# A change to a kernel

A Trainium2 kernel in raw Bass. Each change is traced through the code before it is run; then its result is given, and at the end why.

## The inputs

From the reference program:

~~~python
D_MODEL = 2048
BATCH = 1
SEQ = 256
DEPTH = 1
MLA_HEADS = 16
MLA_QK_DIM = 128
MLA_V_DIM = 128
MLA_Q_RANK = 512
MLA_KV_RANK = 256
IDX_HEADS = 16
IDX_DIM = 64
IDX_TOPK_MAX = 256
Q_BLOCK = 128
GLA_HEADS = 4
GLA_KEY_DIM = D_MODEL // 2
GLA_VAL_DIM = D_MODEL
GLA_GATE_RANK = 16
GLA_GATE_TAU = 16.0
GLA_CHUNK = 64
FFN_HIDDEN = -(-8 * D_MODEL // (3 * 256)) * 256
N_MIXERS = 2
DEEPNORM_ALPHA = (2 * DEPTH) ** 0.25
DEEPNORM_BETA = (8 * DEPTH) ** -0.25
NORM_EPS = 1e-5
kernel_name = "hybrid_dsa_gla_deepnorm"
_drawn_inputs = setup_inputs
def setup_inputs(seed: int = 0) -> dict:
    key = jax.random.key(seed)
    ks = iter(jax.random.split(key, 64))
    def nrm(shape, scale):
        return jax.random.normal(next(ks), shape, jnp.float32) * scale
    def gain(n):
        return 1.0 + nrm((n,), 0.02)
    D, F = D_MODEL, FFN_HIDDEN
    beta = DEEPNORM_BETA
    inp = {"x": nrm((BATCH, SEQ, D), 1.0)}
    inp["l0_w_in"] = nrm((D, MLA_Q_RANK + MLA_KV_RANK + IDX_DIM + IDX_HEADS), D ** -0.5)
    inp["l0_q_norm"] = gain(MLA_Q_RANK)
    inp["l0_kv_norm"] = gain(MLA_KV_RANK)
    inp["l0_w_uq"] = nrm((MLA_Q_RANK, MLA_HEADS * MLA_QK_DIM), MLA_Q_RANK ** -0.5)
    inp["l0_w_qidx"] = nrm((MLA_Q_RANK, IDX_HEADS * IDX_DIM), MLA_Q_RANK ** -0.5)
    inp["l0_w_uk"] = nrm((MLA_HEADS, MLA_QK_DIM, MLA_KV_RANK), MLA_KV_RANK ** -0.5)
    inp["l0_w_uv"] = nrm((MLA_HEADS, MLA_KV_RANK, MLA_V_DIM), MLA_KV_RANK ** -0.5)
    inp["l0_w_out"] = nrm((MLA_HEADS * MLA_V_DIM, D), beta * (MLA_HEADS * MLA_V_DIM) ** -0.5)
    inp["l0_ln1_g"] = gain(D)
    inp["l0_ln1_b"] = nrm((D,), 0.02)
    inp["l0_ffn_gate"] = nrm((D, F), D ** -0.5)
    inp["l0_ffn_up"] = nrm((D, F), D ** -0.5)
    inp["l0_ffn_down"] = nrm((F, D), beta * F ** -0.5)
    inp["l0_ln2_g"] = gain(D)
    inp["l0_ln2_b"] = nrm((D,), 0.02)
    inp["l1_w_in"] = nrm((D, 2 * GLA_KEY_DIM + 2 * GLA_VAL_DIM + GLA_GATE_RANK), D ** -0.5)
    inp["l1_w_gk_up"] = nrm((GLA_GATE_RANK, GLA_KEY_DIM), GLA_GATE_RANK ** -0.5)
    inp["l1_b_gk"] = nrm((GLA_KEY_DIM,), 0.1)
    inp["l1_head_norm"] = gain(GLA_VAL_DIM // GLA_HEADS)
    inp["l1_w_out"] = nrm((GLA_VAL_DIM, D), beta * GLA_VAL_DIM ** -0.5)
    inp["l1_ln1_g"] = gain(D)
    inp["l1_ln1_b"] = nrm((D,), 0.02)
    inp["l1_ffn_gate"] = nrm((D, F), D ** -0.5)
    inp["l1_ffn_up"] = nrm((D, F), D ** -0.5)
    inp["l1_ffn_down"] = nrm((F, D), beta * F ** -0.5)
    inp["l1_ln2_g"] = gain(D)
    inp["l1_ln2_b"] = nrm((D,), 0.02)
    return inp
def setup_inputs(seed=0):
    import zlib
    import numpy as np
    out = dict(_drawn_inputs(seed))
    spreads = {}
    factors = {'l0_q_norm': 5.219,
     'l0_kv_norm': 8.0,
     'l0_ln1_g': 2.674,
     'l0_ln1_b': 2.734,
     'l0_ln2_g': 2.791,
     'l0_ln2_b': 2.75}
    for name, (base, spread) in spreads.items():
        noise = np.random.default_rng([zlib.crc32(name.encode()), seed]).standard_normal(out[name].shape)
        drawn = base * np.exp(spread * noise) if base else spread * noise
        out[name] = __import__('jax').numpy.asarray(drawn.astype(out[name].dtype))
    for name, factor in factors.items():
        out[name] = (out[name] * factor).astype(out[name].dtype)
    return out
~~~

## The kernel

This version passes the check below. Parts that the changes do not touch are left out, as marked.

~~~python
from contextlib import ExitStack
import numpy as np
import concourse.bass as bass
from concourse import mybir
F32 = mybir.dt.float32
F32R = mybir.dt.float32r
ACT = mybir.ActivationFunctionType
ALU = mybir.AluOpType
AX = mybir.AxisListType
P = 128
D = 2048
S = 256
TOK = S // P
KD = D // P
Q_RANK = 512
KV_RANK = 256
IDX_DIM = 64
IDX_HEADS = 16
HEADS = 16
HD = 128
TOPK = min(256, S // 4)
FFN = 5632
KF = FFN // P
ALPHA = 2.0 ** 0.25
EPS = 1e-5
ATTN_SCALE = HD ** -0.5
IDX_SCALE = (IDX_HEADS ** -0.5) * (IDX_DIM ** -0.5)
W_IN = Q_RANK + KV_RANK + IDX_DIM + IDX_HEADS
KQ = Q_RANK // P
KV = KV_RANK // P
GH = 4
GROUPS = HEADS // GH
KEYS = S + P
MASKED = 1e30
NOT_CAUSAL = -3.0e38
TAKEN = -3.4e38
RAW_ELEMS = 2048
HALF = RAW_ELEMS // 2
RING = 4
R_IN = 0
X_BLOCKS = (0, 2)
IN_BLOCKS = (1, 3, 4, 5, 6, 7, 8, 9)
R_QIDX = 10
R_GROUP = 12
R_OUT = R_GROUP + 2 * GROUPS
R_FFN = R_OUT + KD
R_DOWN = R_FFN + 2 * KF
DOWN_K = (6, 5) * 4
X_HALVES = 2 * len(X_BLOCKS)
M_QIDX = 0
M_GROUP = M_QIDX + IDX_HEADS * IDX_DIM // P
M_PER_GROUP = 2 * GH + TOK
M_OUT = M_GROUP + GROUPS * M_PER_GROUP
M_DOWN = M_OUT + KD
def ring_index(v):
    x_before = sum(1 for b in X_BLOCKS for h in (0, 1) if 2 * b + h < v)
    return v - x_before
def layer_kernel(nc, a):
    ctx = ExitStack()
    with ctx:
        def sb(name, shape, dt=F32):
            return ctx.enter_context(nc.sbuf_tensor(name, shape, dt))
        def sem(name):
            return ctx.enter_context(nc.semaphore(name))
# ... lines 65 to 67 left out
        base_a = nc.sbuf_base
        act_t = sb("act_t", [P, KD, 2, S], F32R)
        base_r = nc.sbuf_base
        hid_t = sb("hid_t", [P, KF, 2, S], F32R)
# ... lines 72 to 79 left out
        ln1_gb = sb("ln1_gb", [P, 2, KD])
        def at(base):
            offset = [base]
            def place(name, shape, dt=F32):
                t = nc.alloc_sbuf_tensor_at(name, shape, dt, offset=offset[0])
                offset[0] += int(np.prod(shape[1:])) * 4
                return t
            return place
        place = at(base_a)
# ... lines 89 to 95 left out
        place = at(base_r)
        o_t = place("o_t", [P, HEADS, 2, S], F32R)
        PROJ = Q_RANK + KV_RANK + 2 * IDX_DIM + IDX_HEADS
# ... lines 99 to 102 left out
        qidx_t = place("qidx_t", [P, IDX_HEADS * IDX_DIM // P, S])
        relu = place("relu", [P, 2, KEYS])
        neg_s = place("neg_s", [P, 2, KEYS])
        prob = place("prob", [P, 2, KEYS])
        prob_t = place("prob_t", [P, 2, KEYS])
        sq = place("sq", [P, Q_RANK])
        rms_g = place("rms_g", [P, KQ + KV])
        place = at(base_a)
        ln_rows = place("ln_rows", [P, 4, D])
        ssq = small[:, 0:4]
        rms_v = small[:, 4:8]
        rstd4 = small[:, 8:12]
# ... lines 115 to 120 left out
        row_sum = sb("row_sum", [P, 2, TOK])
        row_inv = sb("row_inv", [P, 2, TOK])
        acc = ctx.enter_context(nc.psum_tensor("acc", [P, 4, 512], F32))
        tp = ctx.enter_context(nc.psum_tensor("tp", [P, 4, 512], F32))
        raw_full = [sem(f"raw_full{i}") for i in range(RING)]
        const_full = sem("const_full")
        rms_full = sem("rms_full")
        xn_full = sem("xn_full")
        rows_full = sem("rows_full")
        out_done = sem("out_done")
        hi_done = sem("hi_done")
        lo_done = sem("lo_done")
        pe_used = sem("pe_used")
        ident_done = sem("ident_done")
        in_full = sem("in_full")
        ssq_done = sem("ssq_done")
        rms_var = sem("rms_var")
        rms_sqrt = sem("rms_sqrt")
# ... lines 139 to 156 left out
        exp_done = sem("exp_done")
        inv_done = sem("inv_done")
        prob_done = sem("prob_done")
        pt_full = sem("pt_full")
        pt_done = sem("pt_done")
        pv_full = sem("pv_full")
        o_hi = sem("o_hi")
        o_lo = sem("o_lo")
# ... lines 165 to 181 left out
        ffn_hi = sem("ffn_hi")
        ffn_lo = sem("ffn_lo")
        x1_step = sem("x1_step")
# ... lines 185 to 191 left out
        def flat(name):
            return a[name].rearrange("n p e -> (n p) e")
        w_out_rows, w_gu_rows, w_down_rows = flat("w_out"), flat("w_gu"), flat("w_down")
        def used_out(tile, half):
            return (pe_used, KD + tile + 1) if half == 0 else (acc_full, M_OUT + tile + 1)
        def used_ffn(tile, j):
            return (pe_used, 2 * KD + 3 * tile + j + 1) if j < 3 else (ffn_full, tile + 1)
        def used_down(tile, j):
            return (pe_used, 2 * KD + 3 * KF + 7 * tile + j + 1) if j < 7 else (acc_full, M_DOWN + tile + 1)
        def used_static(v):
            if v < 2 * R_QIDX:
                return pe_used, sum(1 for b in IN_BLOCKS for h in (0, 1) if 2 * b + h <= v)
            if v < 2 * R_GROUP:
                return acc_full, 2 * (v - 2 * R_QIDX) + 2
            if v < 2 * R_OUT:
                g, j = divmod(v - 2 * R_GROUP, 4)
                return acc_full, M_GROUP + g * M_PER_GROUP + (2, 4, 8, 10)[j]
            return used_out(*divmod(v - 2 * R_OUT, 2))
        @block.sync
        def _(sp):
            def load(r, slot, dst_elems, src, first=False):
                if not first:
                    sp.wait_ge(lo_done, 2 * r - 6)
                sp.dma_start(raw[:, slot, 0:dst_elems], src).then_inc(raw_full[slot], 16)
            for r in range(R_QIDX):
                if r in X_BLOCKS:
                    load(r, r % RING, RAW_ELEMS, a["x_t"][X_BLOCKS.index(r)], first=r < RING)
                else:
                    load(r, r % RING, 2 * W_IN, a["w_in"][in_raw[r]], first=r < RING)
            for n in range(2):
                load(R_QIDX + n, (R_QIDX + n) % RING, RAW_ELEMS, a["w_qidx"][n])
            for g in range(GROUPS):
                r = R_GROUP + 2 * g
                load(r, r % RING, RAW_ELEMS, a["w_uq"][g])
                load(r + 1, (r + 1) % RING, RAW_ELEMS, a["w_ukv"][g])
                if g == 0:
                    sp.dma_start(xn[:], a["x"].rearrange("(t p) d -> p t d", p=P)).then_inc(xn_full, 16)
            with sp.Fori(0, KD // RING) as i:
                for j in range(RING):
                    load(R_OUT + i * RING + j, j, RAW_ELEMS, w_out_rows[bass.ds((i * RING + j) * P, P), :])
            with sp.Fori(0, KF // 2) as i:
                for j in range(RING):
                    load(R_FFN + i * RING + j, j, RAW_ELEMS, w_gu_rows[bass.ds((i * RING + j) * P, P), :])
            for n in range(RING):
                load(R_DOWN + n, n, 11 * P, a["w_down"][n])
            sp.wait_ge(ffn_full, KF)
            for n in range(4):
                row = a["ln_rows"][n:n + 1, :].broadcast_to([P, D])
                sp.dma_start(ln_rows[:, n, :], row).then_inc(rows_full, 16)
            with sp.Fori(1, KD) as i:
                for j in range(RING):
                    load(R_DOWN + i * RING + j, j, 11 * P, w_down_rows[bass.ds((i * RING + j) * P, P), :])
            for c in range(4):
                for t in range(TOK):
                    sp.wait_ge(y_done, 2 * c + t + 1)
                    sp.dma_start(a["out"][t * P:(t + 1) * P, c * 512:(c + 1) * 512],
                                 xn[:, t, c * 512:(c + 1) * 512]).then_inc(out_done, 16)
            sp.wait_ge(out_done, 16 * 8)
        @block.scalar
        def _(act):
            act.dma_start(ln1_gb[:], a["ln1_gb_t"]).then_inc(const_full, 16)
            def hi_static(v):
                r, half = divmod(v, 2)
                if half == 0:
                    act.wait_ge(raw_full[r % RING], 16 * (r // RING + 1))
                if r in X_BLOCKS:
                    k0 = 8 * X_BLOCKS.index(r) + 4 * half
                    src = raw[:, r % RING, half * HALF:(half + 1) * HALF].rearrange("p (k s) -> p k s", s=S)
                    act.activation(act_t[:, k0:k0 + 4, 0, :], src, ACT.Copy).then_inc(hi_done, 1)
                    return
                w = ring_index(v)
                if w >= RING:
                    prev = next(u for u in range(v) if ring_index(u) == w - RING and u // 2 not in X_BLOCKS)
                    act.wait_ge(*used_static(prev))
                n = W_IN if r < R_QIDX else HALF
                act.activation(w_hi[:, w % RING, 0:n], raw[:, r % RING, half * n:(half + 1) * n],
                               ACT.Copy).then_inc(hi_done, 1)
            def take_low(m):
                act.wait_ge(acc_full, m + 1)
                if m >= 2:
                    act.wait_ge(comb_done, m - 1)
                act.activation(low[:, m % 2, :], acc[:, m % 4, S:2 * S], ACT.Copy).then_inc(low_done, 1)
# ... lines 274 to 313 left out
            for h in range(IDX_HEADS):
# ... lines 315 to 317 left out
                act.activation(relu[:, h % 2, :], tp[:, h % 4, 0:KEYS], ACT.Relu,
                               scale=IDX_SCALE).then_inc(relu_done, 1)
            def piece(s):
                g, j = divmod(s, 4)
                m0 = M_GROUP + g * M_PER_GROUP
                if j < 3:
                    for m in {0: (0, 1), 1: (2, 3), 2: (4, 5, 6, 7)}[j]:
                        take_low(m0 + m)
                else:
                    for t in range(TOK):
                        m = m0 + 8 + t
                        act.wait_ge(acc_full, m + 1)
                        act.activation(v_n[:, g % 2, t, 0:S], acc[:, m % 4, 0:S], ACT.Copy)\
                           .then_inc(low_done, 1)
            for s in range(4):
                piece(s)
                hi_static(2 * R_GROUP + 4 + s)
            for s in range(HEADS + 2):
                if s + 4 < HEADS:
                    piece(s + 4)
                    hi_static(2 * R_GROUP + 8 + s)
                if s < HEADS:
                    for t in range(TOK):
                        act.wait_ge(min_done, 2 * s + t + 1)
                        cols = slice(0, P) if t == 0 else slice(P, KEYS)
                        act.activation(prob[:, s % 2, cols], neg_s[:, s % 2, cols], ACT.Exp, scale=-1.0,
                                       bias=row_min[:, s % 2, t:t + 1],
                                       accum_out=row_sum[:, s % 2, t:t + 1]).then_inc(exp_done, 1)
                if 1 <= s <= HEADS:
                    act.wait_ge(pt_full, s)
                    if s >= 3:
                        act.wait_ge(pv_full, s - 2)
                    act.activation(prob_t[:, (s - 1) % 2, :], tp[:, 2, 0:KEYS], ACT.Copy).then_inc(pt_done, 1)
                if s >= 2:
                    act.wait_ge(pv_full, s - 1)
                    act.activation(o_t[:, s - 2, 0, :], tp[:, 3, (s % 2) * S:(s % 2 + 1) * S], ACT.Copy)\
                       .then_inc(o_hi, 1)
            def hi_loop(used, raw_count, half, slot, n=HALF, first=None):
                first = half * n if first is None else first
                if half == 0:
                    act.wait_ge(raw_full[slot], 16 * raw_count)
                act.wait_ge(*used)
                act.activation(w_hi[:, (2 * slot + half) % RING, 0:n], raw[:, slot, first:first + n],
                               ACT.Copy).then_inc(hi_done, 1)
            def take_low_loop(m, bank, c):
                act.wait_ge(acc_full, m + 1)
                act.wait_ge(comb_done, m - 1)
                act.activation(low[:, c, :], acc[:, bank, S:2 * S], ACT.Copy).then_inc(low_done, 1)
            def out_tile(c, i):
                tile = RING * i + c
                for half in (0, 1):
                    hi_loop(used_out(tile - 2, half), R_OUT // RING + 1 + i, half, c)
                take_low_loop(M_OUT + tile - 2, (c - 2) % 4, c % 2)
# ... lines 371 to 386 left out
            def ffn_low_step(tile, c):
                act.wait_ge(ffn_full, tile + 1)
                act.activation(low[:], acc[:, 2 * c:2 * c + 2, S:2 * S], ACT.Copy).then_inc(ffn_low, 1)
            def ffn_silu_step(tile):
                act.wait_ge(ffn_comb, tile + 1)
                act.activation(sig[:], comb[:, 0, :], ACT.Silu).then_inc(ffn_sig, 1)
            def ffn_hi_step(tile):
                act.wait_ge(ffn_hid, tile + 1)
                act.activation(hid_flat[:, bass.ds(tile * 2 * S, S)], hid[:], ACT.Copy).then_inc(ffn_hi, 1)
            def ffn_tile(c, i, older=True):
                tile = 2 * i + c
                for j in range(4):
                    hi_loop(used_ffn(tile - 1, j), R_FFN // RING + 1 + i, j % 2, 2 * c + j // 2)
                    if j == 0 and older:
                        ffn_silu_step(tile - 2)
                    if j == 1 and older:
                        ffn_hi_step(tile - 2)
                ffn_low_step(tile - 1, 1 - c)
            ffn_tile(1, 0, older=False)
            with act.Fori(1, KF // 2) as i:
                ffn_tile(0, i)
                ffn_tile(1, i)
            def down_half(j, i):
                used = used_down(i, j - 4) if j >= 4 else \
                    used_ffn(KF - 1, j) if isinstance(i, int) and i == 0 else used_down(i - 1, j + 4)
                hi_loop(used, R_DOWN // RING + 1 + i, j % 2, j // 2,
                        n=DOWN_K[j] * P, first=(j % 2) * DOWN_K[0] * P)
# ... lines 414 to 423 left out
            def down_tile(c, i):
                for j in range(8):
                    down_half(j, 2 * i + c)
                    if j == 3:
                        take_low_loop(M_DOWN + 2 * i + c - 1, 1 - c, 1 - c)
# ... lines 429 to 442 left out
        def _(dve):
            def lo_static(v):
                r, half = divmod(v, 2)
                dve.wait_ge(hi_done, v + 1)
                if r in X_BLOCKS:
                    k0 = 8 * X_BLOCKS.index(r) + 4 * half
                    src = raw[:, r % RING, half * HALF:(half + 1) * HALF].rearrange("p (k s) -> p k s", s=S)
                    dve.tensor_tensor(act_t[:, k0:k0 + 4, 1, :], src, act_t[:, k0:k0 + 4, 0, :],
                                      ALU.subtract).then_inc(lo_done, 1)
                    return
                w = ring_index(v)
                n = W_IN if r < R_QIDX else HALF
                dve.tensor_tensor(w_lo[:, w % RING, 0:n], raw[:, r % RING, half * n:(half + 1) * n],
                                  w_hi[:, w % RING, 0:n], ALU.subtract).then_inc(lo_done, 1)
            def combine(m, dst):
                dve.wait_ge(low_done, m + 1)
                dve.tensor_tensor(dst, acc[:, m % 4, 0:S], low[:, m % 2, :], ALU.add).then_inc(comb_done, 1)
# ... lines 460 to 498 left out
            def piece(s):
                g, j = divmod(s, 4)
                m0 = M_GROUP + g * M_PER_GROUP
                if j < 2:
                    for n in range(2):
                        combine(m0 + 2 * j + n, q_t[:, g % 2, 2 * j + n, :])
                elif j == 2:
                    for n in range(GH):
                        combine(m0 + GH + n, k_t[:, g % 2, n, :])
                else:
                    for t in range(TOK):
                        m = m0 + 2 * GH + t
                        dve.wait_ge(low_done, m + 1)
                        dve.tensor_copy(v_n[:, g % 2, t, S:2 * S], acc[:, m % 4, S:2 * S]).then_inc(comb_done, 1)
            dve.wait_ge(score_masked, 2)
            for n in range(TOPK // 8):
# ... lines 515 to 517 left out
                for t, cols in blocks:
                    dve.max(top8[:, t, :], src[:, cols]).then_inc(top_step, 1)
                for t, cols in blocks:
                    dve.wait_ge(top_step, 4 * n + t + 1)
                    dve.match_replace(work[:, cols], top8[:, t, :], src[:, cols], TAKEN).then_inc(top_step, 1)
                if n % 2 == 0:
                    piece(n // 2)
# ... lines 525 to 528 left out
            dve.wait_ge(bias_raw, 1)
            dve.tensor_scalar(key_bias[:], key_bias[:], MASKED, None, ALU.mult).then_inc(bias_raw, 1)
            dve.wait_ge(bias_done, 2)
            for s in range(HEADS + 2):
                if s + 4 < HEADS:
                    piece(s + 4)
                    lo_static(2 * R_GROUP + 8 + s)
                if s < HEADS:
                    dve.wait_ge(qk_full, s + 1)
                    if s >= 2:
                        dve.wait_ge(exp_done, 2 * (s - 1))
                    dve.scalar_tensor_tensor(out=neg_s[:, s % 2, :], in0=tp[:, s % 2, 0:KEYS],
                                             scalar=-ATTN_SCALE, in1=key_bias[:], op0=ALU.mult,
                                             op1=ALU.add).then_inc(neg_done, 1)
                    dve.wait_ge(neg_done, s + 1)
                    for t, cols in blocks:
                        dve.tensor_reduce(row_min[:, s % 2, t:t + 1], neg_s[:, s % 2, cols], AX.X, ALU.min)\
                           .then_inc(min_done, 1)
                if s >= 2:
                    dve.wait_ge(o_hi, s - 1)
                    dve.tensor_tensor(o_t[:, s - 2, 1, :], tp[:, 3, (s % 2) * S:(s % 2 + 1) * S],
                                      o_t[:, s - 2, 0, :], ALU.subtract).then_inc(o_lo, 1)
                if s < HEADS:
                    dve.wait_ge(exp_done, 2 * s + 2)
                    dve.reciprocal(row_inv[:, s % 2, :], row_sum[:, s % 2, :]).then_inc(inv_done, 1)
                    dve.wait_ge(inv_done, s + 1)
                    for t, cols in blocks:
                        dve.tensor_scalar(prob[:, s % 2, cols], prob[:, s % 2, cols],
                                          row_inv[:, s % 2, t:t + 1], None, ALU.mult).then_inc(prob_done, 1)
            def lo_loop(v, half, slot, n=HALF, first=None):
                first = half * n if first is None else first
                dve.wait_ge(hi_done, v + 1)
                h = (2 * slot + half) % RING
                dve.tensor_tensor(w_lo[:, h, 0:n], raw[:, slot, first:first + n], w_hi[:, h, 0:n],
                                  ALU.subtract).then_inc(lo_done, 1)
            def combine_loop(m, bank, c):
                dve.wait_ge(low_done, m + 1)
                dve.tensor_tensor(comb[:, c % 2, :], acc[:, bank, 0:S], low[:, c % 2, :], ALU.add)\
                   .then_inc(comb_done, 1)
            def residual(n, bank, tile):
                col = bass.ds(tile * P, P)
                dve.wait_ge(m_tp, n + 1)
                dve.scalar_tensor_tensor(out=xn[:, :, col], in0=xn[:, :, col], scalar=ALPHA,
                                         in1=tp[:, bank, 0:S].rearrange("p (t s) -> p t s", t=TOK),
                                         op0=ALU.mult, op1=ALU.add).then_inc(res_done, 1)
                dve.wait_ge(res_done, n + 1)
                for t in range(TOK):
                    dve.bn_stats(stats[:, t, bass.ds(tile * 6, 6)], xn[:, t, col]).then_inc(stat_done, 1)
            dve.wait_ge(xn_full, 16)
            def out_tile(c, i, with_residual=True):
                tile = RING * i + c
                for half in (0, 1):
                    lo_loop(2 * R_OUT + 2 * tile + half, half, c)
                combine_loop(M_OUT + tile - 2, (c - 2) % 4, c)
                if with_residual:
                    residual(tile - 3, (c - 3) % 4, tile - 3)
# ... lines 585 to 595 left out
            def row_stats(which):
                dve.wait_ge(stat_done, TOK * KD * which)
                for t in range(TOK):
                    dve.bn_aggr(mean_var[:, 2 * t:2 * t + 2], stats[:, t, :])\
                       .then_inc(aggr_done, 1)
                dve.wait_ge(aggr_done, TOK * which)
                dve.tensor_scalar(ln_v, mean_var[:, 1:4:2], EPS, None, ALU.add).then_inc(var_done, 1)
                dve.wait_ge(sqrt_done, which)
                dve.reciprocal(ln_r, ln_s).then_inc(rstd_done, 1)
                dve.wait_ge(rstd_done, which)
# ... lines 606 to 620 left out
            def ffn_combine(tile, c):
                dve.wait_ge(ffn_low, tile + 1)
                dve.tensor_tensor(comb[:], acc[:, 2 * c:2 * c + 2, 0:S], low[:], ALU.add).then_inc(ffn_comb, 1)
            def ffn_mul(tile):
                dve.wait_ge(ffn_sig, tile + 1)
                dve.tensor_tensor(hid[:], sig[:], comb[:, 1, :], ALU.mult).then_inc(ffn_hid, 1)
            def ffn_lo_step(tile):
                dve.wait_ge(ffn_hi, tile + 1)
                dve.tensor_tensor(hid_flat[:, bass.ds(tile * 2 * S + S, S)], hid[:],
                                  hid_flat[:, bass.ds(tile * 2 * S, S)], ALU.subtract).then_inc(ffn_lo, 1)
            def ffn_tile(c, i, older=True):
                tile = 2 * i + c
                for j in range(4):
                    lo_loop(2 * R_FFN + 4 * tile + j, j % 2, 2 * c + j // 2)
                    if j == 0 and older:
                        ffn_mul(tile - 2)
                    if j == 1 and older:
                        ffn_lo_step(tile - 2)
                ffn_combine(tile - 1, 1 - c)
            ffn_tile(1, 0, older=False)
            with dve.Fori(1, KF // 2) as i:
                ffn_tile(0, i)
                ffn_tile(1, i)
            def down_half(j, i):
                lo_loop(2 * R_DOWN + 8 * i + j, j % 2, j // 2, n=DOWN_K[j] * P, first=(j % 2) * DOWN_K[0] * P)
# ... lines 646 to 655 left out
            def down_tile(c, i):
                prev = 2 * i + c - 1
                for j in range(8):
                    down_half(j, 2 * i + c)
                    if j == 3:
                        combine_loop(M_DOWN + prev, 1 - c, 1 - c)
                    if j == 6:
                        residual(KD + prev, 1 - c, prev)
            dve.wait_ge(x1_step, 16)
            down_tile(1, 0)
            with dve.Fori(1, KD // 2) as i:
                down_tile(0, i)
                down_tile(1, i)
            combine_loop(M_DOWN + KD - 1, 1, 1)
            residual(2 * KD - 1, 1, KD - 1)
            row_stats(2)
            dve.scalar_tensor_tensor(out=ln_nmr, in0=mean_var[:, 0:4:2], scalar=-1.0, in1=ln_r,
                                     op0=ALU.mult, op1=ALU.mult).then_inc(nmr_done, 1)
            for c in range(4):
                for t in range(TOK):
                    part = xn[:, t, c * 512:(c + 1) * 512]
                    dve.wait_ge(y_norm, 2 * c + t + 1)
                    dve.tensor_tensor(part, part, ln_rows[:, 2, c * 512:(c + 1) * 512], ALU.mult)\
                       .then_inc(y_gain, 1)
        @block.gpsimd
        def _(pool):
            pool.dma_start(rms_g[:], a["rms_g_t"]).then_inc(rms_full, 16)
            pool.memset(ident[:], 0.0).then_inc(ident_done, 1)
            pool.wait_ge(ident_done, 1)
            pool.affine_select(out=ident[:], in_=ident[:], compare_op=ALU.not_equal, fill=1.0, base=0,
                               pattern=[[-1, P]], channel_multiplier=1).then_inc(ident_done, 1)
            blocks = ((0, slice(0, P), P), (1, slice(P, KEYS), S))
            pool.wait_ge(score_step, 2 * IDX_HEADS)
            for t, cols, n in blocks:
                pool.affine_select(out=score[:, cols], in_=score[:, cols], compare_op=ALU.is_ge,
                                   fill=NOT_CAUSAL, base=t * P, pattern=[[-1, n]], channel_multiplier=1)\
                    .then_inc(score_masked, 1)
            pool.wait_ge(bias_raw, 2)
            for t, cols, n in blocks:
                pool.affine_select(out=key_bias[:, cols], in_=key_bias[:, cols], compare_op=ALU.is_ge,
                                   fill=MASKED, base=t * P, pattern=[[-1, n]], channel_multiplier=1)\
                    .then_inc(bias_done, 1)
            vals = (low, comb)
            for k in range(KD):
                pool.wait_ge(xt_hi, k + 1)
                pool.wait_ge(xt_val, k + 1)
                pool.tensor_tensor(act_t[:, k, 1, :], vals[(k // 2) % 2][:, k % 2, :], act_t[:, k, 0, :],
                                   ALU.subtract).then_inc(xt_lo, 1)
            pool.wait_ge(rows_full, 64)
            n = 0
            for c in range(4):
                for t in range(TOK):
                    part = xn[:, t, c * 512:(c + 1) * 512]
                    pool.tensor_tensor(part, part, ln_rows[:, 0, c * 512:(c + 1) * 512], ALU.mult)\
                        .then_inc(x1_step, 1)
                    n += 1
                    pool.wait_ge(x1_step, n)
                    pool.tensor_tensor(part, part, ln_rows[:, 1, c * 512:(c + 1) * 512], ALU.add)\
                        .then_inc(x1_step, 1)
                    n += 1
            for c in range(4):
                for t in range(TOK):
                    part = xn[:, t, c * 512:(c + 1) * 512]
                    pool.wait_ge(y_gain, 2 * c + t + 1)
                    pool.tensor_tensor(part, part, ln_rows[:, 3, c * 512:(c + 1) * 512], ALU.add)\
                        .then_inc(y_done, 1)
        @block.tensor
        def _(pe):
            def pair(bank, w, e0, rhs, start, stop):
                wh = w_hi[:, w, e0:e0 + P]
                wl = w_lo[:, w, e0:e0 + P]
                if start:
                    pe.matmul(acc[:, bank, :], wh, rhs, start=True, stop=False)
                    return pe.matmul(acc[:, bank, 0:S], wl, rhs[:, 0, :], start=False, stop=False,
                                     skip_group_check=True)
                pe.matmul(acc[:, bank, 0:S], wl, rhs[:, 0, :], start=False, stop=False, skip_group_check=True)
                return pe.matmul(acc[:, bank, :], wh, rhs, start=False, stop=stop)
            spans = ((0, 0, Q_RANK), (1, Q_RANK, W_IN))
            for k in range(KD):
# ... lines 735 to 737 left out
                for t in range(TOK):
                    for x_part, w_part in ((0, w_hi), (0, w_lo), (1, w_hi)):
                        for b, c0, c1 in spans:
                            last = pe.matmul(acc[:, 2 * t + b, 0:c1 - c0],
                                             act_t[:, k, x_part, t * P:(t + 1) * P], w_part[:, w, c0:c1],
                                             start=(k == 0 and x_part == 0 and w_part is w_hi),
                                             stop=(k == KD - 1 and x_part == 1))
                last.then_inc(pe_used, 1)
            pe.wait_ge(ident_done, 2)
            pe.wait_ge(proj_done, 8)
# ... lines 748 to 752 left out
            def project(v, tiles, kts, act_tiles, m0):
                w = ring_index(v) % RING
                pe.wait_ge(lo_done, v + 1)
                for n in range(tiles):
                    m = m0 + n
                    if m >= 4:
                        pe.wait_ge(comb_done, m - 3)
                    for k in range(kts):
                        last = pair(m % 4, w, (n * kts + k) * P, act_tiles[:, k, :, :], k == 0, k == kts - 1)
                    last.then_inc(acc_full, 1)
# ... lines 763 to 766 left out
            for h in range(IDX_HEADS):
# ... lines 768 to 771 left out
                for t, c0, n in ((0, 0, P), (1, P, S)):
                    last = pe.matmul(tp[:, h % 4, c0:c0 + n], qidx_t[rows, h // 2, t * P:(t + 1) * P],
                                     kidx_t[rows, 0:n], start=True, stop=True)
                last.then_inc(logits_full, 1)
            def piece(s):
                g, j = divmod(s, 4)
                m0 = M_GROUP + g * M_PER_GROUP
                v = 2 * R_GROUP + s
                if j < 2:
                    project(v, 2, KQ, cq_t, m0 + 2 * j)
                elif j == 2:
                    project(v, GH, KV, ckv_t, m0 + GH)
                else:
                    w = ring_index(v) % RING
                    pe.wait_ge(lo_done, v + 1)
                    for t in range(TOK):
                        m = m0 + 2 * GH + t
                        pe.wait_ge(comb_done, m - 3)
                        steps = [(k, x, wp) for k in range(KV) for x, wp in ((0, w_hi), (0, w_lo), (1, w_hi))]
                        for n, (k, x, wp) in enumerate(steps):
                            last = pe.matmul(acc[:, m % 4, :], ckv_t[:, k, x, t * P:(t + 1) * P],
                                             wp[:, w, k * 512:(k + 1) * 512], start=(n == 0),
                                             stop=(n == len(steps) - 1))
                        last.then_inc(acc_full, 1)
            for s in range(4):
                piece(s)
            pe.wait_ge(relu_done, IDX_HEADS)
            for s in range(HEADS + 2):
                if s + 4 < HEADS:
                    piece(s + 4)
                if s < HEADS:
                    g, h = divmod(s, GH)
                    pe.wait_ge(comb_done, M_GROUP + (g + 1) * M_PER_GROUP)
                    if s >= 2:
                        pe.wait_ge(neg_done, s - 1)
                    for t, c0, n in ((0, 0, P), (1, P, S)):
                        last = pe.matmul(tp[:, s % 2, c0:c0 + n], q_t[:, g % 2, h, t * P:(t + 1) * P],
                                         k_t[:, g % 2, h, 0:n], start=True, stop=True)
                    last.then_inc(qk_full, 1)
                if 1 <= s <= HEADS:
                    u = s - 1
                    pe.wait_ge(prob_done, 2 * u + 2)
                    if u >= 1:
                        pe.wait_ge(pt_done, u)
                    for n in range(KEYS // P):
                        last = pe.transpose(tp[:, 2, n * P:(n + 1) * P], prob[:, u % 2, n * P:(n + 1) * P],
                                            ident[:])
                    last.then_inc(pt_full, 1)
                if s >= 2:
                    u = s - 2
                    g, h = divmod(u, GH)
                    pe.wait_ge(pt_done, u + 1)
                    if u >= 1:
                        pe.wait_ge(o_lo, u)
                    c0 = (u % 2) * S
                    v_h = [v_n[:, g % 2, t, h * HD:(h + 1) * HD] for t in range(TOK)]
                    pe.matmul(tp[:, 3, c0:c0 + P], v_h[0], prob_t[:, u % 2, 0:P], start=True, stop=True)
                    pe.matmul(tp[:, 3, c0 + P:c0 + S], v_h[0], prob_t[:, u % 2, P:2 * P], start=True, stop=False)
                    pe.matmul(tp[:, 3, c0 + P:c0 + S], v_h[1], prob_t[:, u % 2, 2 * P:3 * P], start=False,
                              stop=True).then_inc(pv_full, 1)
            def turn(n, bank, c):
                for t in range(TOK):
                    last = pe.transpose(tp[:, bank, t * P:(t + 1) * P], comb[:, c, t * P:(t + 1) * P], ident[:])
                last.then_inc(m_tp, 1)
            pe.wait_ge(o_lo, HEADS)
            def out_tile(c, i, prev=True):
                tile = RING * i + c
                pe.wait_ge(comb_done, M_OUT + tile - 3)
                for half in (0, 1):
                    pe.wait_ge(lo_done, 2 * R_OUT + 2 * tile + half + 1)
                    for n in range(8):
                        k = 8 * half + n
                        last = pair(c, (2 * c + half) % RING, n * P, o_t[:, k, :, :], k == 0, k == KD - 1)
                    last.then_inc(*((pe_used, 1) if half == 0 else (acc_full, 1)))
                if prev:
                    pe.wait_ge(comb_done, M_OUT + tile)
# ... lines 848 to 871 left out
            def ffn_tile(c, i, first=False):
                tile = 2 * i + c
                if not (isinstance(i, int) and i == 0):
                    pe.wait_ge(ffn_comb, tile - 1)
                for j in range(4):
                    pe.wait_ge(lo_done, 2 * R_FFN + 4 * tile + j + 1)
                    for n in range(8):
                        k = 8 * (j % 2) + n
                        if first:
                            pe.wait_ge(xt_lo, k + 1)
                        last = pair(2 * c + j // 2, j, n * P, act_t[:, k, :, :], k == 0, k == KD - 1)
                    last.then_inc(*((pe_used, 1) if j < 3 else (ffn_full, 1)))
# ... lines 884 to 888 left out
            def down_tile(c, i, first=False, second=False):
                tile = 2 * i + c
                if first:
                    pe.wait_ge(ffn_comb, KF - 1)
                elif second:
                    pe.wait_ge(ffn_comb, KF)
                else:
                    pe.wait_ge(comb_done, M_DOWN + tile - 1)
                k = 0
                for j in range(8):
                    pe.wait_ge(lo_done, 2 * R_DOWN + 8 * tile + j + 1)
                    if first and j in (0, 7):
                        pe.wait_ge(ffn_lo, KF if j == 7 else KF - 2)
                    for n in range(DOWN_K[j]):
                        last = pair(c, j % RING, n * P, hid_t[:, k, :, :], k == 0, k == KF - 1)
                        k += 1
                    last.then_inc(*((pe_used, 1) if j < 7 else (acc_full, 1)))
                    if j == 2 and not first:
                        pe.wait_ge(comb_done, M_DOWN + tile)
                        if not second:
                            pe.wait_ge(res_done, KD + tile - 2)
                        turn(KD + tile - 1, 1 - c, 1 - c)
# ... lines 911 to 917 left out
_OUT = ((1, S, D), "float32")
def kernel(**inputs):
# ... lines 920 to 922 left out
    def k_tiles(m, cols):
        k, n = m.shape
        return m.reshape(k // P, P, n // cols, cols).transpose(2, 1, 0, 3).reshape(n // cols, P, -1)
# ... lines 926 to 947 left out
    for name, value in arrays.items():
        value = np.ascontiguousarray(value)
        feed["in_" + name] = value
        aps[name] = nc.dram_tensor("in_" + name, value.shape, mybir.dt.from_np(value.dtype),
                                   kind="ExternalInput").ap()
    aps["out"] = nc.dram_tensor("out_0", (S, D), F32, kind="ExternalOutput").ap()
# ... lines 954 to 957 left out
~~~

## The check

Each version is built for the chip and then run in the instruction-level simulator with its race detector on. The run must end, and the outputs must be finite and agree with the reference within bounds. A version can fail by a data race, a semaphore race, a deadlock, NaN or inf, wrong values, a read of memory that it has not written, or a refusal by the build. The simulator fills memory that was never written with NaN and refuses most reads of bytes that still belong to an earlier tile.

## Change 1, to the kernel above

~~~diff
--- before.py
+++ after.py
@@ -103,12 +103,12 @@
         qidx_t = place("qidx_t", [P, IDX_HEADS * IDX_DIM // P, S])
         relu = place("relu", [P, 2, KEYS])
         neg_s = place("neg_s", [P, 2, KEYS])
-        prob = place("prob", [P, 2, KEYS])
+        prob = place("prob", [P, 3, KEYS])
         prob_t = place("prob_t", [P, 2, KEYS])
         sq = place("sq", [P, Q_RANK])
         rms_g = place("rms_g", [P, KQ + KV])
-        place = at(base_a)
-        ln_rows = place("ln_rows", [P, 4, D])
+        ln1_rows = at(base_r + (KF * 2 * S - 2 * D) * 4)("ln1_rows", [P, 2, D])
+        ln2_rows = at(base_a)("ln2_rows", [P, 2, D])
         ssq = small[:, 0:4]
         rms_v = small[:, 4:8]
         rstd4 = small[:, 8:12]
@@ -126,13 +126,13 @@
         const_full = sem("const_full")
         rms_full = sem("rms_full")
         xn_full = sem("xn_full")
-        rows_full = sem("rows_full")
+        ln1_rows_full = sem("ln1_rows_full")
+        ln2_rows_full = sem("ln2_rows_full")
         out_done = sem("out_done")
         hi_done = sem("hi_done")
         lo_done = sem("lo_done")
         pe_used = sem("pe_used")
         ident_done = sem("ident_done")
-        in_full = sem("in_full")
         ssq_done = sem("ssq_done")
         rms_var = sem("rms_var")
         rms_sqrt = sem("rms_sqrt")
@@ -213,6 +213,10 @@
                 if not first:
                     sp.wait_ge(lo_done, 2 * r - 6)
                 sp.dma_start(raw[:, slot, 0:dst_elems], src).then_inc(raw_full[slot], 16)
+            def rows(dst, first, full):
+                for n in range(2):
+                    row = a["ln_rows"][first + n:first + n + 1, :].broadcast_to([P, D])
+                    sp.dma_start(dst[:, n, :], row).then_inc(full, 16)
             for r in range(R_QIDX):
                 if r in X_BLOCKS:
                     load(r, r % RING, RAW_ELEMS, a["x_t"][X_BLOCKS.index(r)], first=r < RING)
@@ -229,15 +233,15 @@
             with sp.Fori(0, KD // RING) as i:
                 for j in range(RING):
                     load(R_OUT + i * RING + j, j, RAW_ELEMS, w_out_rows[bass.ds((i * RING + j) * P, P), :])
+            sp.wait_ge(pv_full, HEADS)
+            rows(ln1_rows, 0, ln1_rows_full)
             with sp.Fori(0, KF // 2) as i:
                 for j in range(RING):
                     load(R_FFN + i * RING + j, j, RAW_ELEMS, w_gu_rows[bass.ds((i * RING + j) * P, P), :])
             for n in range(RING):
                 load(R_DOWN + n, n, 11 * P, a["w_down"][n])
             sp.wait_ge(ffn_full, KF)
-            for n in range(4):
-                row = a["ln_rows"][n:n + 1, :].broadcast_to([P, D])
-                sp.dma_start(ln_rows[:, n, :], row).then_inc(rows_full, 16)
+            rows(ln2_rows, 2, ln2_rows_full)
             with sp.Fori(1, KD) as i:
                 for j in range(RING):
                     load(R_DOWN + i * RING + j, j, 11 * P, w_down_rows[bass.ds((i * RING + j) * P, P), :])
@@ -332,25 +336,25 @@
             for s in range(4):
                 piece(s)
                 hi_static(2 * R_GROUP + 4 + s)
-            for s in range(HEADS + 2):
-                if s + 4 < HEADS:
-                    piece(s + 4)
-                    hi_static(2 * R_GROUP + 8 + s)
+            for s in range(HEADS + 3):
                 if s < HEADS:
                     for t in range(TOK):
                         act.wait_ge(min_done, 2 * s + t + 1)
                         cols = slice(0, P) if t == 0 else slice(P, KEYS)
-                        act.activation(prob[:, s % 2, cols], neg_s[:, s % 2, cols], ACT.Exp, scale=-1.0,
+                        act.activation(prob[:, s % 3, cols], neg_s[:, s % 2, cols], ACT.Exp, scale=-1.0,
                                        bias=row_min[:, s % 2, t:t + 1],
                                        accum_out=row_sum[:, s % 2, t:t + 1]).then_inc(exp_done, 1)
-                if 1 <= s <= HEADS:
-                    act.wait_ge(pt_full, s)
-                    if s >= 3:
-                        act.wait_ge(pv_full, s - 2)
-                    act.activation(prob_t[:, (s - 1) % 2, :], tp[:, 2, 0:KEYS], ACT.Copy).then_inc(pt_done, 1)
-                if s >= 2:
-                    act.wait_ge(pv_full, s - 1)
-                    act.activation(o_t[:, s - 2, 0, :], tp[:, 3, (s % 2) * S:(s % 2 + 1) * S], ACT.Copy)\
+                if s + 4 < HEADS:
+                    piece(s + 4)
+                    hi_static(2 * R_GROUP + 8 + s)
+                if 2 <= s < HEADS + 2:
+                    act.wait_ge(pt_full, s - 1)
+                    if s >= 4:
+                        act.wait_ge(pv_full, s - 3)
+                    act.activation(prob_t[:, s % 2, :], tp[:, 2, 0:KEYS], ACT.Copy).then_inc(pt_done, 1)
+                if s >= 3:
+                    act.wait_ge(pv_full, s - 2)
+                    act.activation(o_t[:, s - 3, 0, :], tp[:, 3, (s % 2) * S:(s % 2 + 1) * S], ACT.Copy)\
                        .then_inc(o_hi, 1)
             def hi_loop(used, raw_count, half, slot, n=HALF, first=None):
                 first = half * n if first is None else first
@@ -529,14 +533,12 @@
             dve.wait_ge(bias_raw, 1)
             dve.tensor_scalar(key_bias[:], key_bias[:], MASKED, None, ALU.mult).then_inc(bias_raw, 1)
             dve.wait_ge(bias_done, 2)
-            for s in range(HEADS + 2):
-                if s + 4 < HEADS:
-                    piece(s + 4)
-                    lo_static(2 * R_GROUP + 8 + s)
+            for s in range(HEADS + 3):
+                if 1 <= s <= HEADS:
+                    dve.wait_ge(exp_done, 2 * s)
+                    dve.reciprocal(row_inv[:, s % 2, :], row_sum[:, (s - 1) % 2, :]).then_inc(inv_done, 1)
                 if s < HEADS:
                     dve.wait_ge(qk_full, s + 1)
-                    if s >= 2:
-                        dve.wait_ge(exp_done, 2 * (s - 1))
                     dve.scalar_tensor_tensor(out=neg_s[:, s % 2, :], in0=tp[:, s % 2, 0:KEYS],
                                              scalar=-ATTN_SCALE, in1=key_bias[:], op0=ALU.mult,
                                              op1=ALU.add).then_inc(neg_done, 1)
@@ -544,17 +546,18 @@
                     for t, cols in blocks:
                         dve.tensor_reduce(row_min[:, s % 2, t:t + 1], neg_s[:, s % 2, cols], AX.X, ALU.min)\
                            .then_inc(min_done, 1)
-                if s >= 2:
-                    dve.wait_ge(o_hi, s - 1)
-                    dve.tensor_tensor(o_t[:, s - 2, 1, :], tp[:, 3, (s % 2) * S:(s % 2 + 1) * S],
-                                      o_t[:, s - 2, 0, :], ALU.subtract).then_inc(o_lo, 1)
-                if s < HEADS:
-                    dve.wait_ge(exp_done, 2 * s + 2)
-                    dve.reciprocal(row_inv[:, s % 2, :], row_sum[:, s % 2, :]).then_inc(inv_done, 1)
-                    dve.wait_ge(inv_done, s + 1)
+                if 1 <= s <= HEADS:
+                    dve.wait_ge(inv_done, s)
                     for t, cols in blocks:
-                        dve.tensor_scalar(prob[:, s % 2, cols], prob[:, s % 2, cols],
+                        dve.tensor_scalar(prob[:, (s - 1) % 3, cols], prob[:, (s - 1) % 3, cols],
                                           row_inv[:, s % 2, t:t + 1], None, ALU.mult).then_inc(prob_done, 1)
+                if s + 4 < HEADS:
+                    piece(s + 4)
+                    lo_static(2 * R_GROUP + 8 + s)
+                if s >= 3:
+                    dve.wait_ge(o_hi, s - 2)
+                    dve.tensor_tensor(o_t[:, s - 3, 1, :], tp[:, 3, (s % 2) * S:(s % 2 + 1) * S],
+                                      o_t[:, s - 3, 0, :], ALU.subtract).then_inc(o_lo, 1)
             def lo_loop(v, half, slot, n=HALF, first=None):
                 first = half * n if first is None else first
                 dve.wait_ge(hi_done, v + 1)
@@ -669,13 +672,14 @@
             combine_loop(M_DOWN + KD - 1, 1, 1)
             residual(2 * KD - 1, 1, KD - 1)
             row_stats(2)
+            dve.wait_ge(ln2_rows_full, 32)
             dve.scalar_tensor_tensor(out=ln_nmr, in0=mean_var[:, 0:4:2], scalar=-1.0, in1=ln_r,
                                      op0=ALU.mult, op1=ALU.mult).then_inc(nmr_done, 1)
             for c in range(4):
                 for t in range(TOK):
                     part = xn[:, t, c * 512:(c + 1) * 512]
                     dve.wait_ge(y_norm, 2 * c + t + 1)
-                    dve.tensor_tensor(part, part, ln_rows[:, 2, c * 512:(c + 1) * 512], ALU.mult)\
+                    dve.tensor_tensor(part, part, ln2_rows[:, 0, c * 512:(c + 1) * 512], ALU.mult)\
                        .then_inc(y_gain, 1)
         @block.gpsimd
         def _(pool):
@@ -701,23 +705,24 @@
                 pool.wait_ge(xt_val, k + 1)
                 pool.tensor_tensor(act_t[:, k, 1, :], vals[(k // 2) % 2][:, k % 2, :], act_t[:, k, 0, :],
                                    ALU.subtract).then_inc(xt_lo, 1)
-            pool.wait_ge(rows_full, 64)
+            pool.wait_ge(ln1_rows_full, 32)
             n = 0
             for c in range(4):
                 for t in range(TOK):
                     part = xn[:, t, c * 512:(c + 1) * 512]
-                    pool.tensor_tensor(part, part, ln_rows[:, 0, c * 512:(c + 1) * 512], ALU.mult)\
+                    pool.tensor_tensor(part, part, ln1_rows[:, 0, c * 512:(c + 1) * 512], ALU.mult)\
                         .then_inc(x1_step, 1)
                     n += 1
                     pool.wait_ge(x1_step, n)
-                    pool.tensor_tensor(part, part, ln_rows[:, 1, c * 512:(c + 1) * 512], ALU.add)\
+                    pool.tensor_tensor(part, part, ln1_rows[:, 1, c * 512:(c + 1) * 512], ALU.add)\
                         .then_inc(x1_step, 1)
                     n += 1
+            pool.wait_ge(ln2_rows_full, 32)
             for c in range(4):
                 for t in range(TOK):
                     part = xn[:, t, c * 512:(c + 1) * 512]
                     pool.wait_ge(y_gain, 2 * c + t + 1)
-                    pool.tensor_tensor(part, part, ln_rows[:, 3, c * 512:(c + 1) * 512], ALU.add)\
+                    pool.tensor_tensor(part, part, ln2_rows[:, 1, c * 512:(c + 1) * 512], ALU.add)\
                         .then_inc(y_done, 1)
         @block.tensor
         def _(pe):
@@ -796,9 +801,7 @@
             for s in range(4):
                 piece(s)
             pe.wait_ge(relu_done, IDX_HEADS)
-            for s in range(HEADS + 2):
-                if s + 4 < HEADS:
-                    piece(s + 4)
+            for s in range(HEADS + 3):
                 if s < HEADS:
                     g, h = divmod(s, GH)
                     pe.wait_ge(comb_done, M_GROUP + (g + 1) * M_PER_GROUP)
@@ -808,22 +811,24 @@
                         last = pe.matmul(tp[:, s % 2, c0:c0 + n], q_t[:, g % 2, h, t * P:(t + 1) * P],
                                          k_t[:, g % 2, h, 0:n], start=True, stop=True)
                     last.then_inc(qk_full, 1)
-                if 1 <= s <= HEADS:
-                    u = s - 1
+                if s + 4 < HEADS:
+                    piece(s + 4)
+                if 2 <= s < HEADS + 2:
+                    u = s - 2
                     pe.wait_ge(prob_done, 2 * u + 2)
                     if u >= 1:
                         pe.wait_ge(pt_done, u)
                     for n in range(KEYS // P):
-                        last = pe.transpose(tp[:, 2, n * P:(n + 1) * P], prob[:, u % 2, n * P:(n + 1) * P],
+                        last = pe.transpose(tp[:, 2, n * P:(n + 1) * P], prob[:, u % 3, n * P:(n + 1) * P],
                                             ident[:])
                     last.then_inc(pt_full, 1)
-                if s >= 2:
-                    u = s - 2
+                if s >= 3:
+                    u = s - 3
                     g, h = divmod(u, GH)
                     pe.wait_ge(pt_done, u + 1)
                     if u >= 1:
                         pe.wait_ge(o_lo, u)
-                    c0 = (u % 2) * S
+                    c0 = (s % 2) * S
                     v_h = [v_n[:, g % 2, t, h * HD:(h + 1) * HD] for t in range(TOK)]
                     pe.matmul(tp[:, 3, c0:c0 + P], v_h[0], prob_t[:, u % 2, 0:P], start=True, stop=True)
                     pe.matmul(tp[:, 3, c0 + P:c0 + S], v_h[0], prob_t[:, u % 2, P:2 * P], start=True, stop=False)
~~~

### Trace

1. Hunks in diff order.
 - `prob` grows to three slots. `ln_rows` splits into `ln1_rows` (tail of the `hid_t` region) and `ln2_rows` (at `base_a`).
 - `rows_full` becomes `ln1_rows_full` and `ln2_rows_full`; `in_full` is removed.
 - Sync: helper `rows`; the ln1 load moves after the w_out loop behind `pv_full`; the ln2 load stays behind `ffn_full`.
 - Scalar: loop of HEADS + 3, exp first, then `piece`, then the `prob_t` copy of head s-2 and the `o_t` copy of head s-3.
 - Vector: reciprocal and scaling move to the next trip, `piece` after them, `o_lo` one trip later.
 - Vector tail and gpsimd: new waits and new row names.
 - Tensor: QK before `piece`; transpose u = s-2, PV u = s-3, `c0` from s.

2. Three-slot `prob`. Exp(s) writes `prob[s % 3]`, last read by the transpose of head s-3, which PE issues in trip s-1. At s = 3, exp waits `min_done` 7, which needs `neg(3)`, which needs `qk_full` 4. QK(3) follows the transpose of head 0 (trip 2) on PE, and the TensorE page states that matmuls finish in program order; a PE transpose is a matmul. Slot 0 is free. The scaling of head s-1 uses slot (s-1) % 3 after `exp_done` 2s, and the transpose waits `prob_done` 2u + 2. Indices agree.

3. Other attention buffers.
 - `neg_s[s % 2]`: at s = 2 the Vector engine has already waited `exp_done` 4, which includes exp(0). The removed `exp_done` wait is covered.
 - `row_sum[s % 2]`: exp(2) overwrites head 0's sums. The reciprocal of head 0 ran in trip 1 and `inv_done` 1 was waited there, before min(2).
 - `row_inv[s % 2]` is written and read in the same trip s with the same parity, behind `inv_done` s. The overwrite of trip s-2's value comes after `exp_done` 2s. Exp(s-1) needs min(s-1), issued after the scaling of trip s-2 on a strict FIFO engine with a drain per op, so the old reader has consumed it.
 - `prob_t[s % 2]` for head s-2 overwrites head s-4; `pv_full` s-3 covers that PV. At s = 4 the wait is 1, which is PV(0).
 - `tp` bank 2 waits `pt_done` u; bank 3 waits `o_lo` u; both copies use half s % 2, as does the new `c0`. At s = 18, u = 15 and all use half 0.

4. Do the group buffers survive the extra trip of delay? `v_n[g % 2]` for group 2 is written after PE's piece 11, in trip 7. Group 0's last PV is head 3, in trip 6, ahead of it on PE. `q_t` of group 2 is written after piece 8 in trip 4, after QK(3) in trip 3. QK(4) waits `comb_done` for group 1, whose piece 7 is issued in trip 3. Safe.

5. Is there a cycle? Trip s on PE: QK(s), piece(s+4), transpose(s-2), PV(s-3). QK(s) needs `neg_done` s-1, from trip s-2. Scalar exp(s) needs only QK(s) and min(s); its piece needs PE's piece. Vector needs exp(s-1), then QK(s), then the pieces, then `o_hi` s-2, which Scalar reaches after PV(s-3). PE's transpose needs scaling from trip s-1, and PV needs `pt_done` s-2, copied in trip s-1. At s = 0 QK, exp and pieces run; at s = 18 only PV(15), its copy and `o_lo` 16. Each wait points backwards or to an earlier item of the same trip. `hi_static(2 * R_GROUP + 8 + s)` waits for the accumulation of piece s+4, already taken. No cycle.

6. Sync wait `pv_full` HEADS. It follows the w_out loop, whose last load needs `lo_done` from the output projection. That lies after attention, so the wait is reachable, and the next w_gu loads are not needed for it.

7. Where do `ln1_rows` lie? `hid_t` takes 44 * 2 * 256 * 4 = 90112 bytes per partition. The offset is (22528 - 4096) * 4 = 73728, and the size is 2 * 2048 * 4 = 16384, ending exactly at 90112. A `hid_t` tile is 2048 bytes, so the rows occupy tiles 36 to 43. The earlier attention tensors in the region are finished once PV(15) is done, as far as the printed ones show; some placements are left out.

8. Who overwrites tiles 36 to 43, and after what? Scalar writes `hid_flat[:, bass.ds(tile * 2 * S, S)]` after `ffn_hid` tile + 1; Vector writes the low half after `ffn_hi`. At tile 36 the chain is `ffn_hid` 37 from Vector's `ffn_mul`, `ffn_sig` 37 from Scalar, `ffn_comb` 37, `ffn_low`, `ffn_full` 37 from PE, and PE's weights through `lo_done`. None comes from gpsimd's row operations.
 The reader is `pool.tensor_tensor(part, part, ln1_rows[:, 0, ...], ALU.mult)` and its add counterpart, sixteen operations that increment only `x1_step`.
 Could `xt_lo` order them? PE waits `xt_lo` k + 1 in the first FFN tile, but gpsimd increments it sixteen times before it reaches `pool.wait_ge(ln1_rows_full, 32)`. That orders nothing later.
 Could `x1_step` do it? The printed wait is `dve.wait_ge(x1_step, 16)`, just before `down_tile(1, 0)`, after the FFN loop. An unseen earlier wait on it is excluded: in the passing version `x1_step` could not start until `rows_full` 64, whose loads followed `ffn_full` KF, so such a wait before tile 36 would have hung.

9. The row DMA against the same tiles: Sync issues it and goes on to the w_gu loads; only gpsimd waits `ln1_rows_full`. The DMA page says DMAs through the same engine are not ordered in completion. Tile 36 is far down the FFN, so the values may well be right in time, but only timing separates gpsimd's reads from the writes there.

10. Remaining places. `ln2_rows` sits over the first 16384 bytes of `act_t`, loaded after `ffn_full` 44, when PE has finished reading `act_t`. Both users wait for 32, the full count of two DMAs. Pool's earlier rewriting of `xn` follows `xt_hi` 16; the lines of the transposes of `xn` are left out, as are any uses of `in_full`.

11. Weighing: the attention rotation holds. The fault is the reuse of `hid_t` tiles 36 to 43: gpsimd's reads of `ln1_rows` have no ordering with the FFN writes there. An ordering-based detector should report a data race, whereas values would probably stay right. The residual doubt is a detector that only looks at overlap in time.

Verdict before the run: it fails with a data race (chance of passing: 17 in 100).

### Result

The version failed with a data race.

~~~text
RaceCondition: Single-core race (core 0)
WRITE(hid_t) without proper synchronization with prior op READ(ln1_rows_68) which is Pool instruction #31, but this WRITE is only synchronized with Pool instructions through #28.
Prior Instruction I-2461 :  PL TensorTensor out=[dt.float32@xn_set+2048:[[4096, 128], [1, 512]]] in=[dt.float32@xn_set+2048:[[4096, 128], [1, 512]], dt.float32@ln1_rows_68_set:[[4096, 128], [1, 512]]] op=AluOpType.mult  update:S[x1_step]++1
Current Instruction I-995 : ACT Activation out=[dt.float32r@hid_t_set:R[Activation_tmp_993][[22528, 128], [1, 256]]] in=[dt.float32@hid_set:[[256, 128], [1, 256]], 0, 1, 0] func=ActivationFunctionType.Copy  update:S[ffn_hi]++1
~~~

## Trying a fix

Step 8 found it. Pool #31, whose operands make it the c=0, t=1 multiply by `ln1_rows`, is read-side; the `ffn_hi` Activation writing `hid_t` knows Pool only through #28. A repair makes Scalar await `x1_step` 16 before tile 36; through `ln1_rows_full` this also orders step 9's DMA.

~~~diff
--- before.py
+++ after.py
@@ -408,5 +408,10 @@
                 ffn_low_step(tile - 1, 1 - c)
             ffn_tile(1, 0, older=False)
-            with act.Fori(1, KF // 2) as i:
+            rows_trip = (KF - 2 * D // (2 * S)) // 2 + 1
+            with act.Fori(1, rows_trip) as i:
+                ffn_tile(0, i)
+                ffn_tile(1, i)
+            act.wait_ge(x1_step, 16)
+            with act.Fori(rows_trip, KF // 2) as i:
                 ffn_tile(0, i)
                 ffn_tile(1, i)
~~~

`rows_trip` is (44 - 8) // 2 + 1 = 19, and trip 19 writes tile 36 first. The wait for all sixteen steps stands before it, and Vector's low half follows through `ffn_hi`. Pool's row work needs nothing from these trips, so no cycle arises. The rows stay prefetched during the FFN. Risks are a detector that treats register-held addresses as the whole tensor, and a later fault around `ln2_rows`. Neither weighs much. Chance of passing: 86 in 100.

The patched version passed the check.

The run confirms that `x1_step` 16 before trip 19 closes the reported race, and that no deadlock or second fault follows in the simulator; the patched version was not run on a chip. This is a cure. Tiles 0 to 35 can still be written beside Pool's row work, and that overlap is given up only from tile 36. No hunk of change 1 is taken back. The row DMA's order was not tested alone.

## Why change 1 failed

The rule comes from the check's message: a write must be ordered after every earlier access of another engine to the same bytes, however far apart in time they usually fall. Before the change, `ln_rows` lay over `act_t`, not `hid_t`, and was loaded after `ffn_full` KF, so these writes never met a row.

The Trainium skill's architecture overview calls unsynchronised access by independent engines a real hazard, so the result on a chip could be wrong too. Whether it would read wrong rows was not run.

The trace in hindsight. The forecast was right, and for the right cause. Step 8 decided it, and step 7's 73728, 16384 and tiles 36 to 43 recount correctly. Read of the whole `hid_t` region, step 7's last sentence is too wide: `o_t` is placed at `base_r`, and the output projection still reads it after PV(15). It does no harm, because `o_t` takes 16 * 2 * 256 * 4 = 32768 bytes and so ends below 73728.

Step 9's second pair, the row DMA against Scalar's write, is not named by the message; the patched version orders it, because Pool waits `ln1_rows_full` 32 before its first `x1_step`.

The patched version keeps the attention rotation of steps 2 to 5 and passes, which bears those steps out for the simulator only. Steps 7 and 10 noted left-out placements and transposes; step 8 excluded an unseen early wait by argument.

To carry over. When a buffer is moved into the unused tail of another that is filled progressively, convert the offset to tiles and see that the write of each overlapped tile is ordered, directly or through other waits, after every earlier access to its bytes; a wait after the filling loop comes too late.
